# A change to a kernel

A Trainium2 kernel in Tile. Each change is traced through the code before it is run; then its result is given, and at the end why.

## The inputs

From the reference program:

~~~python
D_MODEL = 1024
BATCH = 1
SEQ = 256
DEPTH = 1
HEAD_DIM = 64
NSA_HEADS = 8
NSA_KV_GROUPS = 2
NSA_REP = NSA_HEADS // NSA_KV_GROUPS
CMP_BLOCK = 32
CMP_STRIDE = 16
CMP_HIDDEN = 128
SLC_BLOCK = 64
SLC_TOP = 16
NSA_WINDOW = 512
NSA_QBLOCK = 64
FORCE_SCORE = 1.0e4
DIL_CONFIGS = ((128, 1), (512, 4), (2048, 16))
DIL_GROUPS = 3
DIL_HEADS_PER_GROUP = 4
DIL_HEADS = DIL_GROUPS * DIL_HEADS_PER_GROUP
DIL_QBLOCK = 128
D_FF = 2816
CONV_WIDTH = 3
RMS_EPS = 1e-6
NEG_INF = -1e30
D_IN = (NSA_HEADS * HEAD_DIM + 6 * NSA_KV_GROUPS * HEAD_DIM + 3 * NSA_HEADS
        + 3 * DIL_HEADS * HEAD_DIM + 2 * D_MODEL)
kernel_name = "hybrid_nsa_dilated_gated_merge"
_drawn_inputs = setup_inputs
def setup_inputs(seed: int = 0) -> dict:
    key = jax.random.key(seed)
    ks = jax.random.split(key, 20)
    f = jnp.float32
    dh = HEAD_DIM
    def nrm(k, shape, scale):
        return jax.random.normal(k, shape, f) * scale
    return {
        "x": jax.random.normal(ks[0], (BATCH, SEQ, D_MODEL), f),
        "g_mix": 1.0 + nrm(ks[1], (DEPTH, D_MODEL), 0.01),
        "w_in": nrm(ks[2], (DEPTH, D_MODEL, D_IN), D_MODEL ** -0.5),
        "pe_cmp_k": nrm(ks[3], (DEPTH, CMP_BLOCK, dh), 0.1),
        "w_cmp_k1": nrm(ks[4], (DEPTH, CMP_BLOCK * dh, CMP_HIDDEN), (CMP_BLOCK * dh) ** -0.5),
        "w_cmp_k2": nrm(ks[5], (DEPTH, CMP_HIDDEN, dh), CMP_HIDDEN ** -0.5),
        "pe_cmp_v": nrm(ks[6], (DEPTH, CMP_BLOCK, dh), 0.1),
        "w_cmp_v1": nrm(ks[7], (DEPTH, CMP_BLOCK * dh, CMP_HIDDEN), (CMP_BLOCK * dh) ** -0.5),
        "w_cmp_v2": nrm(ks[8], (DEPTH, CMP_HIDDEN, dh), CMP_HIDDEN ** -0.5),
        "w_proj_nsa": nrm(ks[9], (DEPTH, NSA_HEADS * dh, D_MODEL), (NSA_HEADS * dh) ** -0.5),
        "w_proj_dil": nrm(ks[10], (DEPTH, DIL_HEADS_PER_GROUP * dh, D_MODEL), (DIL_HEADS_PER_GROUP * dh) ** -0.5),
        "w_out": nrm(ks[11], (DEPTH, D_MODEL, D_MODEL), D_MODEL ** -0.5),
        "g_ffn": 1.0 + nrm(ks[12], (DEPTH, D_MODEL), 0.01),
        "w_up": nrm(ks[13], (DEPTH, D_MODEL, 2 * D_FF), D_MODEL ** -0.5),
        "conv_w": nrm(ks[14], (DEPTH, CONV_WIDTH, D_FF), CONV_WIDTH ** -0.5),
        "conv_b": nrm(ks[15], (DEPTH, D_FF), 0.01),
        "w_down": nrm(ks[16], (DEPTH, D_FF, D_MODEL), D_FF ** -0.5),
        "g_final": 1.0 + nrm(ks[17], (D_MODEL,), 0.01),
    }
def setup_inputs(seed=0):
    import zlib
    import numpy as np
    out = dict(_drawn_inputs(seed))
    spreads = {}
    factors = {'g_mix': 8.0,
     'pe_cmp_k': 8.0,
     'pe_cmp_v': 9.743,
     'g_ffn': 30.866,
     'conv_b': 41.613,
     'g_final': 33.064}
    for name, (base, spread) in spreads.items():
        noise = np.random.default_rng([zlib.crc32(name.encode()), seed]).standard_normal(out[name].shape)
        drawn = base * np.exp(spread * noise) if base else spread * noise
        out[name] = __import__('jax').numpy.asarray(drawn.astype(out[name].dtype))
    for name, factor in factors.items():
        out[name] = (out[name] * factor).astype(out[name].dtype)
    return out
~~~

## The kernel

This version passes the check below.

~~~python
from contextlib import ExitStack
import numpy as np
import concourse.bass as bass
import concourse.bacc as bacc
import concourse.masks as masks
import concourse.tile as tile
from concourse import mybir
from concourse.bass_utils import run_bass_kernel_spmd
F32 = mybir.dt.float32
F32R = mybir.dt.float32r
I32 = mybir.dt.int32
AF = mybir.ActivationFunctionType
OP = mybir.AluOpType
PSUM = bass.MemoryType.PSUM
S = 256
D = 1024
DFF = 2816
NF = DFF // 256
DIN = 5656
LAG = 2
CHUNKS = (1, 1, 2, 2, 2)
SHARED = {7: 1024, 8: 1024, 9: 1024, 11: 1024, 25: 1024, 26: 1024, 27: 1024, 28: 1024}
EPS = 1e-6
BIG = 1e30
UW = 2240
SLOPE_A = [float(s) for s in (2.0 ** (-8.0 * np.arange(1, 9) / 8)).astype(np.float32)]
SLOPE_B = [float(s) for s in (2.0 ** (-8.0 * np.arange(1, 13) / 12)).astype(np.float32)]
INS = ["x", "g_mix", "w_in", "pe_cmp_k", "w_cmp_k1", "w_cmp_k2", "pe_cmp_v", "w_cmp_v1", "w_cmp_v2",
       "w_proj_nsa", "w_proj_dil", "w_out", "g_ffn", "w_up", "conv_w", "conv_b", "w_down", "g_final"]
def blocks(w):
    def kc(m, *rng):
        m = m.reshape(m.shape[0] // 128, 128, m.shape[1]).transpose(1, 0, 2)
        return np.concatenate([m[:, :, c0:c1] for c0, c1 in rng], axis=2)
    wi, wu, wd = w["w_in"][0], w["w_up"][0], w["w_down"][0]
    b = [kc(wi, (512, 768)), kc(wi, (768, 896), (1024, 1152)), kc(wi, (896, 1024), (1152, 1304)),
         None, kc(w["w_cmp_k1"][0], (0, 128)), None, kc(w["w_cmp_v1"][0], (0, 128))]
    for i in range(2):
        b[3 + 2 * i] = kc(wi, *[(h * 64, h * 64 + 64) for h in (2 * i, 2 * i + 4, 2 * i + 1, 2 * i + 5)])
    b += [kc(wi, (c, c + 256)) for c in range(1304, DIN, 256)]
    pn = w["w_proj_nsa"][0].reshape(2, 4, 64, D).transpose(1, 0, 2, 3).reshape(512, D)
    b += [kc(pn, (0, 512)), kc(w["w_proj_dil"][0], (0, D)), kc(pn, (512, 1024))]
    b += [kc(w["w_out"][0], (c, c + 256)) for c in range(0, D, 256)]
    for j in range(NF + LAG):
        if j < NF:
            b += [kc(wu, (c, c + 256)) for c in (j * 256, DFF + j * 256)]
        if j >= LAG:
            b.append(kc(wd[(j - LAG) * 256:(j - LAG + 1) * 256], (0, D)))
    return [m.reshape(128, -1) for m in b]
def small(w):
    def t(v):
        return v.reshape(-1, 128).T
    return np.concatenate([t(w["g_mix"]), t(w["g_ffn"]), t(w["conv_b"]), t(w["conv_w"]), t(w["pe_cmp_k"]),
                           t(w["pe_cmp_v"]), w["w_cmp_k2"][0], w["w_cmp_v2"][0]], axis=1)
class Unit:
    def __init__(self, n, mm, evac=None, split=None, pre=None):
        self.n, self.mm, self.evac, self.split, self.pre = n, mm, evac, split, pre
        self.raw = self.hi = self.lo = None
def build(ctx, tc, a, out):
    nc = tc.nc
    V, A, P, T = nc.vector, nc.scalar, nc.gpsimd, nc.tensor
    const = ctx.enter_context(tc.tile_pool(name="const", bufs=1))
    wraw = ctx.enter_context(tc.tile_pool(name="wraw", bufs=3))
    wsp = ctx.enter_context(tc.tile_pool(name="wsp", bufs=3))
    ps = ctx.enter_context(tc.tile_pool(name="ps", bufs=2, space=PSUM))
    ctx.enter_context(tc.manual_schedule())
    def pd(shape, tag="d"):
        return ps.tile([128] + shape, F32, name="ps_" + tag, tag=tag, bufs=1 if tag == "s" else 2)
    xT = const.tile([128, 8, S], F32, name="xT")
    sm_ = const.tile([128, 264], F32, name="small")
    ident = const.tile([128, 128], F32, name="ident")
    masks.make_identity(nc, ident)
    cst = const.tile([128, 4], F32, name="cst")
    V.memset(cst[:, 0:2], -0.5)
    V.memset(cst[:, 2:3], 1.0 / D)
    V.memset(cst[:, 3:4], EPS)
    nhalf, inv_d, epsc = cst[:, 0:2], cst[:, 2:3], cst[:, 3:4]
    units = []
    def split_tiles(u):
        u.hi = wsp.tile([128, UW], F32R, name="whi", tag="hi")
        u.lo = wsp.tile([128, UW], F32R, name="wlo", tag="lo")
    def split_hi(u, c0=0, c1=None):
        c1 = c1 or u.n
        A.activation(u.hi[:, c0:c1], u.raw[:, c0:c1], AF.Copy)
    def split_lo(u, c0=0, c1=None, eng=None):
        c1 = c1 or u.n
        (eng or V).tensor_sub(u.lo[:, c0:c1], u.raw[:, c0:c1], u.hi.bitcast(F32)[:, c0:c1])
    def split_range(u, c0, c1):
        split_hi(u, c0, c1)
        split_lo(u, c0, c1)
    def hi_of(i):
        if 2 <= i < len(units):
            split_tiles(units[i])
            (units[i].split or (split_hi, split_lo))[0](units[i])
    def lo_of(i):
        if 2 <= i < len(units):
            if i in SHARED:
                split_lo(units[i], 0, SHARED[i])
                split_lo(units[i], SHARED[i], 2048, P)
                return
            (units[i].split or (split_hi, split_lo))[1](units[i])
    def load_range(u, c0, c1, q=None):
        (q or nc.sync).dma_start(u.raw[:, c0:c1], bass.AP(tensor=a["wts"].tensor, offset=a["wts"].offset + u.off + c0,
                                                          ap=[[u.n, 128], [1, c1 - c0]]))
    def load_unit(u):
        u.raw = wraw.tile([128, UW], F32, name="raw", tag="raw")
        load_range(u, 0, u.n)
    def parts(groups, w_stationary=True, start=True, stop=True):
        banks = set()
        for (bank, po, ks) in groups:
            for (wh, wl, xh, xl) in ks:
                for x in (xh, xl):
                    l, r = (wh, x) if w_stationary else (x, wh)
                    T.matmul(po, l, r, start=start and bank not in banks, stop=False, skip_group_check=True)
                    banks.add(bank)
        for (bank, po, ks) in groups:
            for n, (wh, wl, xh, xl) in enumerate(ks):
                l, r = (wl, xh) if w_stationary else (xh, wl)
                T.matmul(po, l, r, start=False, stop=stop and n == len(ks) - 1, skip_group_check=True)
    def w3(u, k):
        n = u.n // k
        return (u.hi[:, :u.n].rearrange("p (k c) -> p k c", k=k),
                u.lo[:, :u.n].rearrange("p (k c) -> p k c", k=k))
    hTh = const.tile([128, 8, S], F32R, name="hTh")
    hTl = const.tile([128, 8, S], F32R, name="hTl")
    G1, G2, CB, peT = sm_[:, 0:8], sm_[:, 8:16], sm_[:, 16:38], sm_[:, 104:136]
    w2 = sm_[:, 136:264].rearrange("p (i c) -> p i c", i=2)
    def CW(w, t):
        return sm_[:, 38 + 22 * w + t:39 + 22 * w + t]
    def split_x(kt, g):
        A.activation(hTh[:, kt], xT[:, kt], AF.Copy, scale=g[:, kt:kt + 1])
        V.scalar_tensor_tensor(hTl[:, kt], xT[:, kt], g[:, kt:kt + 1], hTh.bitcast(F32)[:, kt],
                               op0=OP.mult, op1=OP.subtract)
    def mean_sq(acc, tag):
        p = pd([2], tag)
        for t in range(2):
            T.matmul(p[:, t:t + 1], acc[:, t * 128:(t + 1) * 128], inv_d, start=True, stop=True)
        return p
    def rstd_of(p, name):
        rs = const.tile([128, 2], F32, name=name)
        A.activation(rs, p, AF.Identity, bias=epsc)
        P.tensor_tensor(out=rs, in0=rs, in1=nhalf, op=OP.pow)
        return rs
    def rows_of(rs, name, tag):
        p = pd([S], tag)
        for t in range(2):
            T.matmul(p[:, t * 128:(t + 1) * 128], rs[:, t:t + 1].to_broadcast([128, 128]), ident,
                     start=True, stop=True)
        R = const.tile([128, S], F32, name=name)
        A.activation(R, p, AF.Copy)
        return R
    def bc(R, n):
        return R[:, None, :].to_broadcast([128, n, R.shape[-1]])
    st = ExitStack()
    att = st.enter_context(tc.tile_pool(name="att", bufs=1))
    qa = att.tile([128, 4, S], F32, name="qa")
    Vn = att.tile([128, 2, 280], F32, name="Vn")
    qb = att.tile([128, 6, S], F32, name="qb")
    kb = att.tile([128, 6, S], F32, name="kb")
    vb = att.tile([128, 2, 3, 256], F32, name="vb")
    QS = att.tile([128, 8, S], F32R, name="QS")
    KH = att.tile([128, 2, 2, S], F32R, name="KH")
    KL = att.tile([128, 2, S], F32R, name="KL")
    XC = att.tile([128, 4, 520], F32R, name="XC", tag="MB")
    gates = att.tile([128, 2, 24], F32, name="gates")
    oah = att.tile([128, 4, S], F32R, name="oah")
    oal = att.tile([128, 4, S], F32R, name="oal")
    obh = att.tile([128, 2, S], F32R, name="obh")
    obl = att.tile([128, 2, S], F32R, name="obl")
    rt = {}
    def mmT(u, tiles, k, xh, xl, tag="d"):
        p = pd([len(tiles), S], tag)
        wh, wl = w3(u, k)
        parts([(0, p[:, i], [(wh[:, kt, c * 128:c * 128 + 128], wl[:, kt, c * 128:c * 128 + 128], xh[:, kt], xl[:, kt])
                             for kt in range(k)]) for i, c in enumerate(tiles)])
        return p
    def mm_plain(u):
        u.p = mmT(u, [0, 1], 8, hTh, hTl)
    def mm_chunks(chunks, hooks=()):
        def f(u):
            hk = dict(hooks)
            u.p = pd([2, S])
            wh, wl = w3(u, 8)
            k0 = 0
            for n in chunks:
                for q, (l, r) in enumerate(((wh, hTh), (wl, hTh), (wh, hTl))):
                    for i in range(2):
                        for kt in range(k0, k0 + n):
                            T.matmul(u.p[:, i], l[:, kt, i * 128:i * 128 + 128], r[:, kt],
                                     start=kt == 0 and i == 0 and q == 0, stop=kt == 7 and q == 2,
                                     skip_group_check=True)
                k0 += n
                if k0 in hk:
                    hk[k0]()
        return f
    def mm_nat(u, n):
        wh, wl = w3(u, 8)
        if 2 * n <= 512:
            p = pd([2, n])
            u.p = [p[:, 0], p[:, 1]]
        else:
            p = pd([2, 512], "s")
            u.p = [p[:, 0, :n], p[:, 1, :n]]
        parts([(t if 2 * n > 512 else 0, u.p[t],
                [(wh[:, kt], wl[:, kt], hTh[:, kt, t * 128:t * 128 + 128], hTl[:, kt, t * 128:t * 128 + 128])
                 for kt in range(8)]) for t in range(2)], False)
    xr = {}
    def ev_cmp(u):
        R = rt["R"]
        t = att.tile([128, 2, 2, 128], F32, name="E", tag="E", bufs=2)
        f = att.tile([128, 4, 256], F32, name="PT", tag="PT", bufs=2)
        for i in range(2):
            p = u.p[:, i].rearrange("p (s two) -> p two s", two=2)
            Rv = R.rearrange("p (s two) -> p two s", two=2)
            for g in range(2):
                for par in range(2):
                    V.tensor_tensor(out=t[par * 64:par * 64 + 64, i, g, :], in0=p[g * 64:g * 64 + 64, par],
                                    in1=Rv[g * 64:g * 64 + 64, par], op=OP.mult)
            for hf in range(2):
                P.tensor_tensor(out=f[:, 2 * i + hf].rearrange("p (c m) -> p c m", m=8),
                                in0=t[:, i].rearrange("p g (c m) -> p (g c) m", m=8),
                                in1=peT[:, None, i * 16 + hf * 8:i * 16 + hf * 8 + 8].to_broadcast([128, 32, 8]),
                                op=OP.add)
        xr["f"] = f
    def split_cmp(i):
        f = xr["f"][:, 2 * i:2 * i + 2]
        hi, lo = XC[:, 2 * i:2 * i + 2, 0:256], XC[:, 2 * i:2 * i + 2, 256:512]
        A.activation(hi, f, AF.Copy)
        P.tensor_sub(lo, f, XC.bitcast(F32)[:, 2 * i:2 * i + 2, 0:256])
    def mm_first(u):
        split_tiles(units[2])
        split_range(units[2], 0, 1120)
        ps_ = [pd([2, S]) for _ in range(2)]
        k0 = 0
        for n in CHUNKS:
            for v in range(2):
                u = units[v]
                u.p = ps_[v]
                wh, wl = w3(u, 8)
                for q, (l, r) in enumerate(((wh, hTh), (wl, hTh), (wh, hTl))):
                    for i in range(2):
                        for kt in range(k0, k0 + n):
                            T.matmul(u.p[:, i], l[:, kt, i * 128:i * 128 + 128], r[:, kt],
                                     start=kt == 0 and i == 0 and q == 0, stop=kt == 7 and q == 2,
                                     skip_group_check=True)
                if k0 + n == 8 and v == 0:
                    norm1()
                    split_range(units[2], 1120, 2240)
            k0 += n
    units.append(Unit(2048, mm_first, ev_cmp))
    def ev_k(dst, lo, n=2, scale=None):
        def f(u):
            if scale is None:
                V.tensor_tensor(out=dst[:, lo:lo + n], in0=u.p, in1=bc(rt["R"], n), op=OP.mult)
            else:
                V.scalar_tensor_tensor(dst[:, lo:lo + n], u.p, scale, bc(rt["R"], n), op0=OP.mult, op1=OP.mult)
        return f
    def norm1():
        p = mean_sq(rt["acc1"], "o")
        rt["rs"] = rstd_of(p, "rs")
    def ev_ka(u):
        k = att.tile([128, 2, S], F32, name="E", tag="E", bufs=2)
        V.tensor_tensor(out=k, in0=u.p, in1=bc(rt["R"], 2), op=OP.mult)
        for g in range(2):
            h = slice(g * 64, g * 64 + 64)
            o = slice(64 - g * 64, 128 - g * 64)
            A.activation(KH[h, g], k[h], AF.Copy)
            V.tensor_sub(KL[h], k[h], KH.bitcast(F32)[h, g])
            A.activation(KH[o, g], k[h], AF.Copy)
    units.append(Unit(2048, lambda u: None, ev_ka))
    def w1_parts(u, i):
        dst = (u.hi, u.lo)[i]
        r = u.raw[:, i * 1024:i * 1024 + 1024].rearrange("p (m c) -> p m c", m=8)
        return [x[:, :2048].rearrange("p (m h c) -> p m h c", m=8, h=2) for x in (dst, dst.bitcast(F32))] + [r]
    def w1_hi(u):
        for i in range(2):
            d, _, r = w1_parts(u, i)
            A.activation(d[:, :, 0], r, AF.Copy)
    def w1_lo(u):
        for i in range(2):
            d, h, r = w1_parts(u, i)
            (P if i else V).tensor_sub(d[:, :, 1], r, h[:, :, 0])
    def mm_w1(i):
        def f(u):
            if i == 0:
                rt["ph"] = pd([2, 2, 128])
            p = rt["ph"]
            for m in range(16):
                w = (u.hi, u.lo)[m // 8][:, :2048].rearrange("p (m c) -> p m c", m=8)
                o = (m // 8) * 8 + m % 8
                x = XC[:, 2 * i + m // 8, o:o + 505:8]
                T.matmul(p[0:64, i].rearrange("p h c -> p (h c)"), x, w[:, m % 8], start=m == 0, stop=m == 15,
                         skip_group_check=True)
        return f
    def ev_v(u):
        for t in range(2):
            A.activation(Vn[:, t, :], u.p[t], AF.Copy, scale=rt["rs"][:, t:t + 1])
    def gates_of():
        A.activation(gates, Vn[:, :, 256:280], AF.Exp, scale=-1.0)
        V.tensor_scalar(gates, gates, 1.0, None, op0=OP.add)
        V.reciprocal(gates, gates)
    units.append(Unit(2240, lambda u: mm_nat(u, 280), ev_v))
    def q_parts(i):
        for g in range(2):
            h = slice(g * 64, g * 64 + 64)
            o = slice(64 - g * 64, 128 - g * 64)
            q = slice(g * 4 + 2 * i, g * 4 + 2 * i + 2)
            A.activation(QS[h, q], qa[h, 2 * i:2 * i + 2], AF.Copy)
            V.tensor_sub(QS[o, q], qa[h, 2 * i:2 * i + 2], QS.bitcast(F32)[h, q])
    units.append(Unit(2048, mm_plain, ev_k(qa, 0, scale=-0.125)))
    units.append(Unit(2048, mm_w1(0), split=(w1_hi, w1_lo)))
    units.append(Unit(2048, mm_plain, ev_k(qa, 2, scale=-0.125)))
    units.append(Unit(2048, mm_w1(1), split=(w1_hi, w1_lo)))
    for i in range(3):
        units.append(Unit(2048, mm_plain, ev_k(qb, 2 * i, scale=-0.125)))
    for i in range(3):
        units.append(Unit(2048, mm_plain, ev_k(kb, 2 * i)))
    def ev_vb(i):
        def f(u):
            for t in range(2):
                A.activation(vb[:, t, i, :], u.p[t], AF.Copy, scale=rt["rs"][:, t:t + 1])
        return f
    for i in range(3):
        units.append(Unit(2048, lambda u: mm_nat(u, 256), ev_vb(i)))
    ML = {}
    def ev_ml(i):
        def f(u):
            ab = i // 4
            if i % 4 == 0:
                ML[ab] = att.tile([128, 8, S], F32, name="ML%d" % ab, tag="MA" if ab == 0 else "MB")
            ev_k(ML[ab], 2 * (i % 4))(u)
        return f
    for i in range(8):
        units.append(Unit(2048, mm_plain, ev_ml(i)))
    mixh, mixl = [], []
    def mix_out(i, h):
        if h == 0:
            mixh.append(att.tile([128, 4, S], F32R, name="mixh", tag="E", bufs=2))
            mixl.append(att.tile([128, 4, S], F32R, name="mixl", tag="PT", bufs=2))
        hs = slice(4 * i + 2 * h, 4 * i + 2 * h + 2)
        ho = slice(2 * h, 2 * h + 2)
        m = ML[0][:, hs]
        V.tensor_tensor(out=m, in0=m, in1=ML[1][:, hs], op=OP.add)
        A.activation(mixh[i][:, ho], m, AF.Copy)
        V.tensor_sub(mixl[i][:, ho], m, mixh[i].bitcast(F32)[:, ho])
    def mm_pd(u):
        for h in range(4):
            p = mmT(u, [2 * h, 2 * h + 1], 2, obh, obl, "do"[h % 2])
            mB = ML[1][:, 2 * h:2 * h + 2]
            V.tensor_tensor(out=mB, in0=p, in1=mB, op=OP.mult)
            if h % 2:
                mix_out(0, h // 2)
    def mm_pn(i):
        def f(u):
            for h in range(2):
                p = mmT(u, [2 * h, 2 * h + 1], 4, oah, oal)
                m = ML[0][:, 4 * i + 2 * h:4 * i + 2 * h + 2]
                V.tensor_tensor(out=m, in0=p, in1=m, op=OP.mult)
                if i:
                    mix_out(1, h)
        return f
    units.append(Unit(2048, mm_pn(0)))
    units.append(Unit(2048, mm_pd))
    units.append(Unit(2048, mm_pn(1)))
    def mm_out(u):
        u.p = pd([2, S], "o")
        wh, wl = w3(u, 8)
        for k in range(4):
            for q, (l, r) in enumerate(((wh, mixh), (wl, mixh), (wh, mixl))):
                for i in range(2):
                    for kt in (2 * k, 2 * k + 1):
                        T.matmul(u.p[:, i], l[:, kt, i * 128:i * 128 + 128], r[kt // 4][:, kt % 4],
                                 start=kt == 0 and i == 0 and q == 0, stop=k == 3 and q == 2, skip_group_check=True)
    def ev_out(c):
        def f(u):
            x = xT[:, 2 * c:2 * c + 2]
            V.tensor_tensor(out=x, in0=x, in1=u.p, op=OP.add)
            for k in range(2):
                split_x(2 * c + k, G2)
            if c == 0:
                rt["sqs"] = att.tile([128, 4, 2, S], F32, name="sqs", tag="MA")
            sq = rt["sqs"][:, c]
            P.tensor_tensor(out=sq, in0=x, in1=x, op=OP.mult)
            if c:
                P.tensor_tensor(out=sq, in0=sq, in1=rt["sq"], op=OP.add)
            rt["sq"] = sq
            if c == 3:
                rt["acc2"] = const.tile([128, S], F32, name="acc2")
                P.tensor_tensor(out=rt["acc2"], in0=sq[:, 0], in1=sq[:, 1], op=OP.add)
        return f
    for c in range(4):
        units.append(Unit(2048, mm_out, ev_out(c)))
    ffn = {}
    def ev_u(j):
        def f(u):
            f_ = ffn["pool"]
            U = f_.tile([128, 2, S + 2], F32, name="U", tag="U", bufs=2)
            V.memset(U[:, :, 0:2], 0.0)
            V.tensor_tensor(out=U[:, :, 2:], in0=u.p, in1=bc(rt["R2"], 2), op=OP.mult)
            C = f_.tile([128, 2, S], F32, name="C", tag="C", bufs=2)
            for c in range(2):
                t = 2 * j + c
                A.activation(C[:, c], U[:, c, 2:], AF.Identity, scale=CW(2, t), bias=CB[:, t:t + 1])
            for w in (1, 0):
                for c in range(2):
                    t = 2 * j + c
                    V.scalar_tensor_tensor(C[:, c], U[:, c, w:w + S], CW(w, t), C[:, c], op0=OP.mult, op1=OP.add)
            ffn["C", j] = C
        return f
    def pre_g(j):
        def f(u):
            C = ffn["C", j]
            A.activation(C, C, AF.Gelu_apprx_tanh)
            V.tensor_tensor(out=C, in0=C, in1=bc(rt["R2"], 2), op=OP.mult)
        return f
    def ev_g(j):
        def f(u):
            f_ = ffn["pool"]
            M = f_.tile([128, 2, S], F32, name="M", tag="M", bufs=2)
            V.tensor_tensor(out=M, in0=u.p, in1=ffn["C", j], op=OP.mult)
            ffn["M", j] = M
        return f
    def post_g(j):
        def f():
            f_ = ffn["pool"]
            M = ffn["M", j]
            h = f_.tile([128, 2, S], F32R, name="ah", tag="ah", bufs=4)
            l = f_.tile([128, 2, S], F32R, name="al", tag="al", bufs=4)
            A.activation(h, M, AF.Copy)
            V.tensor_sub(l, M, h.bitcast(F32))
            ffn["a", j] = (h, l)
        return f
    def mm_down_part(u, j, tcs):
        wh, wl = w3(u, 2)
        h, l = ffn["a", j]
        parts([((t, ch), ffn["y"][t][ch],
                [(wh[:, kt, ch * 512:ch * 512 + 512], wl[:, kt, ch * 512:ch * 512 + 512],
                  h[:, kt, t * 128:t * 128 + 128], l[:, kt, t * 128:t * 128 + 128]) for kt in range(2)])
               for (t, ch) in tcs], False, start=j == 0, stop=j == NF - 1)
    def mm_down(j):
        def f(u):
            if j == 0:
                s2 = pd([2, 512], "s")
                ta = pd([512], "t")
                tb = pd([512], "t")
                ffn["y"] = [[s2[:, 0], s2[:, 1]], [ta, tb]]
            if j < NF - 2:
                mm_down_part(u, j, [(t, ch) for t in range(2) for ch in range(2)])
        return f
    def norm2():
        rt["rs2"] = rstd_of(mean_sq(rt["acc2"], "o"), "rs2")
    def mm_up(j, o):
        def f(u):
            if j == 0 and o == 0:
                mm_chunks((6, 2))(u)
            elif j == 0:
                mm_chunks((4, 4), [(4, norm2)])(u)
            else:
                u.p = mmT(u, [0, 1], 8, hTh, hTl, "do"[j % 2])
        return f
    NFIRST = len(units)
    downs = [Unit(2048, mm_down(j)) for j in range(NF)]
    for j in range(NF + LAG):
        if j < NF:
            units.append(Unit(2048, mm_up(j, 0), ev_u(j)))
            units.append(Unit(2048, mm_up(j, 1), ev_g(j), pre=pre_g(j)))
        if j >= LAG:
            units.append(downs[j - LAG])
    off = 0
    for u in units:
        u.off = off
        off += 128 * u.n
    tabs = {}
    base = att.tile([128, 256], F32, name="base")
    pen = att.tile([128, 4, 256], F32, name="pen")
    def tables_pool1():
        P.iota(base, pattern=[[-1, 256]], base=128, channel_multiplier=1, allow_small_or_imprecise_dtypes=True)
        P.memset(pen[:, 0:2], 0.0)
        P.affine_select(out=pen[:, 0:2], in_=pen[:, 0:2], pattern=[[0, 2], [-1, 256]], compare_op=OP.is_ge, fill=BIG,
                        base=128, channel_multiplier=1)
    def tables_pool2():
        TC = att.tile([128, 2, 4, 2, 16], F32, name="TC")
        cb = att.tile([128, 2, 16], F32, name="cb")
        P.iota(cb, pattern=[[128, 2], [-16, 16]], base=-31, channel_multiplier=1, allow_small_or_imprecise_dtypes=True)
        P.affine_select(out=pen[:, 1], in_=pen[:, 1], pattern=[[1, 256]], compare_op=OP.is_ge, fill=BIG,
                        base=0, channel_multiplier=-1)
        bi = att.tile([128, 257], I32, name="bi", tag="TB", bufs=2)
        P.iota(bi[:, 0:256], pattern=[[-1, 256]], base=256, channel_multiplier=1)
        P.iota(bi[:, 256:257], pattern=[[0, 1]], base=0, channel_multiplier=1)
        for j in range(4):
            for g in range(2):
                P.tensor_scalar(TC[:, :, j, g, :], cb, SLOPE_A[g * 4 + j], None, op0=OP.mult)
        for t in range(2):
            P.affine_select(out=TC[:, t].rearrange("p j g c -> p (j g) c"), in_=TC[:, t].rearrange("p j g c -> p (j g) c"),
                            pattern=[[0, 8], [-16, 16]], compare_op=OP.is_ge, fill=BIG, base=128 * t - 31,
                            channel_multiplier=1)
        TA = att.tile([128, 8, 256], F32, name="TA", tag="MA")
        tabs.update(TC=TC, TA=TA, cb=cb, bi=bi)
    def tables_dve():
        M01 = att.tile([128, 2, 16], F32, name="M01")
        V.tensor_scalar(M01, tabs["cb"], 0.0, None, op0=OP.is_ge)
        pi = att.tile([128, 512], I32, name="pi", tag="TB", bufs=2)
        bi = tabs["bi"]
        for i, r in enumerate((4, 16)):
            V.tensor_scalar(pi[:, i * 256:i * 256 + 256], bi[:, 0:256], r - 1, None, op0=OP.bitwise_and)
        V.tensor_scalar(pen[:, 2:4].rearrange("p a b -> p (a b)"), pi, 0.0, BIG, op0=OP.is_gt, op1=OP.mult)
        mg = att.tile([128, 2], F32, name="mg")
        pj = att.tile([128, 1], I32, name="pj")
        V.tensor_scalar(pj, bi[:, 256:257], 16, None, op0=OP.bitwise_and)
        V.tensor_scalar(mg[:, 0:1], pj, 0.0, None, op0=OP.is_equal)
        V.tensor_scalar(mg[:, 1:2], pj, 0.0, None, op0=OP.is_gt)
        tabs.update(M01=M01, mg=mg)
    def tables_pool3():
        P.affine_select(out=pen[:, 2:4], in_=pen[:, 2:4], pattern=[[0, 2], [-1, 256]], compare_op=OP.is_ge, fill=BIG,
                        base=128, channel_multiplier=1)
    def table(out, slope, kind):
        V.scalar_tensor_tensor(out, base, slope, pen[:, kind], op0=OP.mult, op1=OP.add)
    def nsa_tables(j):
        for h in (j, j + 4):
            table(tabs["TA"][:, h], SLOPE_A[h], 0)
    cmp_ = {}
    def cmp_sum():
        S2 = att.tile([64, 2, 128], F32, name="S2", tag="c1")
        p = rt["ph"][0:64]
        A.activation(S2, p[:, :, 0], AF.Copy)
        V.tensor_tensor(out=S2, in0=p[:, :, 1], in1=S2, op=OP.add)
        cmp_["S2"] = S2
    def cmp_fold():
        cmp_["cm"] = pd([512], "o")
        p = cmp_["cm"][:, 0:64].rearrange("p (i c) -> p i c", i=2)
        for i in range(2):
            T.matmul(p[:, i], cmp_["S2"][:, i], tabs["E2"], start=True, stop=True)
    def cmp_gelu():
        w = att.tile([128, 3, 64], F32, name="gl")
        x, y, e = w[:, 0], w[:, 1], w[:, 2]
        A.activation(x, cmp_["cm"][:, 0:64], AF.Copy)
        V.tensor_tensor(out=y, in0=x, in1=x, op=OP.mult)
        V.tensor_scalar(y, y, 0.044715, 1.0, op0=OP.mult, op1=OP.add)
        V.tensor_tensor(out=y, in0=y, in1=x, op=OP.mult)
        V.tensor_scalar(y, y, -50.0, None, op0=OP.max)
        A.activation(e, y, AF.Exp, scale=-2.0 * float(np.sqrt(2.0 / np.pi)))
        V.tensor_scalar(e, e, 1.0, None, op0=OP.add)
        V.reciprocal(e, e)
        hk = att.tile([128, 32], F32, name="hk")
        hv = att.tile([128, 4, 32], F32, name="hv")
        V.tensor_tensor(out=hk, in0=x[:, 0:32], in1=e[:, 0:32], op=OP.mult)
        V.tensor_tensor(out=hv, in0=x[:, None, 32:64].to_broadcast([128, 4, 32]),
                        in1=e[:, None, 32:64].to_broadcast([128, 4, 32]), op=OP.mult)
        cmp_["hk"], cmp_["hv"] = hk, hv
    def cmp_kv():
        p = cmp_["cm"][:, 64:224]
        for g in range(2):
            T.matmul(p[g * 64:g * 64 + 64, 0:32], w2[:, 0, :], cmp_["hk"], start=True, stop=True)
        T.matmul(p[:, 64:128], cmp_["hv"].rearrange("p r c -> p (r c)"), w2[:, 1, :], start=True, stop=True)
        cmp_["pkv"] = p
    def cmp_kv_ev():
        p = cmp_["pkv"]
        kc = cmp_["kc"]
        for g in range(2):
            V.tensor_copy(kc[g * 64:g * 64 + 64, g * 16:g * 16 + 16], p[g * 64:g * 64 + 64, g * 16:g * 16 + 16])
        vc = att.tile([128, 2, 64], F32, name="vc")
        for g in range(2):
            V.tensor_scalar(vc[:, g, :], p[:, 64:128], tabs["mg"][:, g:g + 1], None, op0=OP.mult)
        cmp_["vc"] = vc
    class Cmp:
        def qk(self):
            p = cmp_["cm"][:, 256:512].rearrange("p (t j c) -> p t j c", t=2, j=4)
            for t in range(2):
                for j in range(4):
                    T.matmul(p[:, t, j], qa[:, j, t * 128:(t + 1) * 128], cmp_["kc"], start=True, stop=True)
            self.p = p
        def sm(self):
            E = att.tile([128, 2, 8, 16], F32, name="Ec", tag="c1")
            st_ = att.tile([128, 3, 2, 8], F32, name="cst")
            mn, dn, f = st_[:, 0], st_[:, 1], st_[:, 2]
            V.tensor_tensor(out=E, in0=self.p.rearrange("p t j (g c) -> p t (j g) c", g=2),
                            in1=tabs["TC"].rearrange("p t j g c -> p t (j g) c"), op=OP.add)
            V.tensor_reduce(out=mn, in_=E, op=OP.min, axis=mybir.AxisListType.X)
            V.tensor_tensor(out=E, in0=E, in1=mn[:, :, :, None].to_broadcast([128, 2, 8, 16]), op=OP.subtract)
            A.activation(E, E, AF.Exp, scale=-1.0)
            self.E, self.dn, self.f = E, dn, f
        def sm2(self):
            E, dn, f = self.E, self.dn, self.f
            for t in range(2):
                V.tensor_tensor(out=E[:, t], in0=E[:, t], in1=tabs["M01"][:, t, None, :].to_broadcast([128, 8, 16]),
                                op=OP.mult)
            V.tensor_reduce(out=dn, in_=E, op=OP.add, axis=mybir.AxisListType.X)
            V.tensor_scalar(dn, dn, 1e-30, None, op0=OP.max)
            V.reciprocal(dn, dn)
            for t in range(2):
                V.tensor_tensor(out=f[:, t].rearrange("p (j g) -> p j g", g=2),
                                in0=dn[:, t].rearrange("p (j g) -> p j g", g=2),
                                in1=gates[:, t].rearrange("p (g j b) -> p j g b", g=2, j=4)[:, :, :, 0], op=OP.mult)
            V.tensor_tensor(out=E, in0=E, in1=f[:, :, :, None].to_broadcast([128, 2, 8, 16]), op=OP.mult)
        def tr(self):
            p = pd([S], "t")
            for t in range(2):
                T.transpose(p[:, t * 128:(t + 1) * 128], self.E[:, t].rearrange("p h c -> p (h c)"), ident)
            self.pt = p
        def te(self):
            pT = att.tile([128, S], F32, name="pcT")
            V.tensor_copy(pT, self.pt)
            cmp_["pT"] = pT
        def pv(self):
            pass
        def fin(self):
            pass
    oA, oB = {}, {}
    class Nsa:
        def __init__(self, j, t):
            self.j, self.t, self.nk = j, t, 128 * (t + 1)
        def qk(self):
            j, t, nk = self.j, self.t, self.nk
            self.s = pd([2, 512], "s")
            for g in range(2):
                o = self.s[:, g, :2 * nk].rearrange("p (b k) -> p b k", b=2)
                q = QS[:, g * 4 + j, t * 128:(t + 1) * 128]
                h = slice(g * 64, g * 64 + 64)
                T.matmul(o, q, KH[:, g, :, :nk], start=True, stop=False)
                T.matmul(o, q[h], KL[h, :, :nk], start=False, stop=True)
        def sm(self):
            j, t, nk = self.j, self.t, self.nk
            E = att.tile([128, 1024], F32, name="E", tag="E", bufs=2)
            self.E = E[:, :4 * nk].rearrange("p (a k) -> p a k", a=4)
            st_ = att.tile([128, 12], F32, name="ast", tag="ast", bufs=2)
            mn, dn, f = st_[:, 0:4], st_[:, 4:8], st_[:, 8:12]
            if t == 1 and j:
                nsa_tables(j)
            for g in range(2):
                for b in range(2):
                    i = 2 * g + b
                    V.tensor_tensor_reduce(out=self.E[:, i], in0=self.s[:, g, b * nk:(b + 1) * nk],
                                           in1=tabs["TA"][:, g * 4 + j, 256 - nk:256], scale=1.0, scalar=3e38,
                                           op0=OP.add, op1=OP.min, accum_out=mn[:, i:i + 1])
            for i in range(4):
                A.activation(self.E[:, i], self.E[:, i], AF.Exp, bias=mn[:, i:i + 1], scale=-1.0,
                             accum_out=dn[:, i:i + 1])
            self.st = st_
        def sm2(self):
            j, t, nk = self.j, self.t, self.nk
            dn, f = self.st[:, 4:8], self.st[:, 8:12]
            V.tensor_scalar(dn, dn, 1e-30, None, op0=OP.max)
            V.reciprocal(dn, dn)
            gt = gates[:, t].rearrange("p (g j b) -> p g j b", g=2, j=4)[:, :, j, 1:3]
            V.tensor_tensor(out=f.rearrange("p (g b) -> p g b", g=2), in0=dn.rearrange("p (g b) -> p g b", g=2),
                            in1=gt, op=OP.mult)
            for i in range(4):
                V.tensor_scalar(self.E[:, i], self.E[:, i], f[:, i:i + 1], None, op0=OP.mult)
        def tr(self):
            n = self.nk // 128
            self.pt = []
            sl = [(g, b, k) for k in range(n) for b in range(2) for g in range(2)]
            for q in range(n):
                p = pd([4, 128], "t")
                for i, (g, b, k) in enumerate(sl[4 * q:4 * q + 4]):
                    T.transpose(p[:, i], self.E[:, 2 * g + b, k * 128:(k + 1) * 128], ident)
                self.pt.append(p)
        def te(self):
            n = self.nk // 128
            self.PT = att.tile([128, 8, 128], F32, name="PT", tag="PT", bufs=2)
            for q in range(n):
                if q == 0:
                    A.activation(self.PT[:, 0:4], self.pt[0], AF.Copy)
                else:
                    V.tensor_copy(self.PT[:, 4:8], self.pt[1])
        def pv(self):
            j, t = self.j, self.t
            if t == 1:
                oA[j] = pd([S], "o")
            n = self.nk // 128
            i = 0
            for k in range(n):
                for b in range(2):
                    for g in range(2):
                        T.matmul(oA[j][g * 64:g * 64 + 64, t * 128:(t + 1) * 128],
                                 Vn[:, k, b * 128 + g * 64:b * 128 + g * 64 + 64], self.PT[:, i],
                                 start=t == 1 and i < 2, stop=False, skip_group_check=True)
                        i += 1
            if t == 0 and j:
                cmp_pv(j)
        def fin(self):
            if self.t == 0 and self.j:
                nsa_out(self.j)
    def cmp_pv(j):
        T.matmul(oA[j], cmp_["vc"][j * 32:j * 32 + 32].rearrange("p g d -> p (g d)"),
                 cmp_["pT"][j * 32:j * 32 + 32, :], start=False, stop=True, skip_group_check=True,
                 tile_position=(j * 32, 0))
    def nsa_out(j):
        A.activation(oah[:, j], oA[j], AF.Copy)
        V.tensor_sub(oal[:, j], oA[j], oah.bitcast(F32)[:, j])
    class Dil:
        def __init__(self, s, t):
            self.s, self.t, self.nk = s, t, 128 * (t + 1)
        def qk(self):
            s, t, nk = self.s, self.t, self.nk
            pf = pd([2, 512], "s")
            self.ps = pf.rearrange("p b c -> p (b c)")[:, :3 * nk].rearrange("p (g k) -> p g k", g=3)
            h = slice((s % 2) * 64, (s % 2) * 64 + 64)
            for g in range(3):
                T.matmul(self.ps[:, g], qb[h, 2 * g + s // 2, t * 128:(t + 1) * 128],
                         kb[h, 2 * g + s // 2, :nk], start=True, stop=True)
        def sm(self):
            s, t, nk = self.s, self.t, self.nk
            E = att.tile([128, 1024], F32, name="E", tag="E", bufs=2)
            self.E = E[:, :3 * nk].rearrange("p (g k) -> p g k", g=3)
            st_ = att.tile([128, 12], F32, name="ast", tag="ast", bufs=2)
            mn, dn = st_[:, 0:1], st_[:, 4:5]
            if t == 1:
                tabs["TB"] = att.tile([128, 3, 256], F32, name="TB", tag="TB", bufs=2)
                for g in range(3):
                    table(tabs["TB"][:, g], SLOPE_B[g * 4 + s], g + 1)
            V.tensor_tensor_reduce(out=self.E, in0=self.ps, in1=tabs["TB"][:, :, 256 - nk:256], scale=1.0,
                                   scalar=3e38, op0=OP.add, op1=OP.min, accum_out=mn)
            A.activation(self.E, self.E, AF.Exp, bias=mn, scale=-1.0, accum_out=dn)
            self.dn = dn
        def sm2(self):
            dn = self.dn
            V.tensor_scalar(dn, dn, 1e-30, None, op0=OP.max)
            V.reciprocal(dn, dn)
            V.tensor_scalar(self.E, self.E, dn, None, op0=OP.mult)
        def tr(self):
            n = self.nk // 128
            self.sl = [(g, k) for k in range(n) for g in range(3)]
            self.pt = []
            for i in range(0, len(self.sl), 4):
                p = pd([4, 128], "t")
                for q, (g, k) in enumerate(self.sl[i:i + 4]):
                    T.transpose(p[:, q], self.E[:, g, k * 128:(k + 1) * 128], ident)
                self.pt.append(p)
        def te(self):
            self.PT = att.tile([128, 8, 128], F32, name="PT", tag="PT", bufs=2)
            n = len(self.sl)
            A.activation(self.PT[:, 0:min(4, n)], self.pt[0][:, :min(4, n)], AF.Copy)
            if n > 4:
                V.tensor_copy(self.PT[:, 4:n], self.pt[1][:, :n - 4])
        def pv(self):
            s, t = self.s, self.t
            if s % 2 == 0 and t == 1:
                oB[s // 2] = pd([S], "o")
            o = oB[s // 2]
            h = slice((s % 2) * 64, (s % 2) * 64 + 64)
            for i, (g, k) in enumerate(self.sl):
                T.matmul(o[h, t * 128:(t + 1) * 128], vb[:, k, g, s * 64:s * 64 + 64], self.PT[:, i],
                         start=i == 0, stop=i == len(self.sl) - 1, skip_group_check=True)
        def fin(self):
            if self.s % 2 and self.t == 0:
                j = self.s // 2
                A.activation(obh[:, j], oB[j], AF.Copy)
                V.tensor_sub(obl[:, j], oB[j], obh.bitcast(F32)[:, j])
    LA = 5
    loaded = 3
    u0, u1 = units[0], units[1]
    def load_to(n):
        nonlocal loaded
        while loaded < min(n, len(units)):
            load_unit(units[loaded])
            loaded += 1
    for u in (u0, u1):
        u.raw = wraw.tile([128, UW], F32, name="raw", tag="raw")
        split_tiles(u)
    wm = att.tile([128, 512], F32, name="PT", tag="PT", bufs=2)
    V.memset(wm, 0.0)
    nc.scalar.dma_start(sm_, a["small"])
    pre = att.tile([128, 1], F32, name="pre")
    A.activation(pre, wm[:, 0:1], AF.Exp)
    pw = pd([512], "t")
    for n in (512, 512):
        T.matmul(pw[:, :n], wm[:, :128], wm[:, :n], start=True, stop=True)
    k0 = 0
    for n in CHUNKS:
        nc.sync.dma_start(xT[:, k0:k0 + n], a["xT"][:, k0:k0 + n])
        for u in (u0, u1):
            load_range(u, k0 * 256, (k0 + n) * 256)
        k0 += n
    kc0 = att.tile([128, 32], F32, name="kc0")
    V.memset(kc0, 0.0)
    cmp_["kc"] = kc0
    for i in range(4):
        V.memset(XC.bitcast(F32)[:, i, 512:520], 0.0)
    E2 = att.tile([64, 32], F32, name="E2")
    V.tensor_tensor(out=E2, in0=ident[0:64, 0:32], in1=ident[0:64, 32:64], op=OP.add)
    tabs["E2"] = E2
    tables_pool1()
    units[2].raw = wraw.tile([128, UW], F32, name="raw", tag="raw")
    for c in (0, 1120):
        load_range(units[2], c, c + 1120)
    sq1 = att.tile([128, 8, S], F32, name="sq1", tag="MA")
    k0 = 0
    for n in CHUNKS:
        for kt in range(k0, k0 + n):
            split_x(kt, G1)
        for u in (u0, u1):
            split_range(u, k0 * 256, (k0 + n) * 256)
        k0 += n
    for c in range(4):
        q = sq1[:, 2 * c:2 * c + 2]
        P.tensor_tensor(out=q, in0=xT[:, 2 * c:2 * c + 2], in1=xT[:, 2 * c:2 * c + 2], op=OP.mult)
        if c:
            P.tensor_tensor(out=q, in0=q, in1=sq1[:, 2 * c - 2:2 * c], op=OP.add)
    rt["acc1"] = sq1[:, 0]
    P.tensor_tensor(out=rt["acc1"], in0=sq1[:, 6], in1=sq1[:, 7], op=OP.add)
    items = {9: [Cmp()]}
    seq = [Nsa(j, t) for j in range(4) for t in (1, 0)] + [Dil(s, t) for s in range(4) for t in (1, 0)]
    for n, it in enumerate(seq):
        items.setdefault(6 + n, []).append(it)
    def at(i):
        return items.get(i, [])
    post = []
    for i, u in enumerate(units):
        load_to(i + LA)
        for it in at(i - 3):
            it.fin()
        for it in at(i - 2):
            it.te()
        for it in at(i - 1):
            it.sm()
        if i == 8:
            cmp_gelu()
        if i != 1:
            lo_of(i + 1)
        for it in at(i - 1):
            it.sm2()
        if i == 4:
            q_parts(0)
        if i == 5:
            gates_of()
        if i == 7:
            cmp_sum()
        if i == 9:
            cmp_kv_ev()
        if i == 12:
            nsa_out(0)
        if i in (23, 24):
            m = ML[i - 23]
            A.activation(m, m, AF.Sigmoid)
        if i == NFIRST:
            st.close()
            ffn["pool"] = ctx.enter_context(tc.tile_pool(name="ffn", bufs=1))
            gf = ffn["pool"].tile([128, D], F32, name="gf")
            nc.scalar.dma_start(gf, bass.AP(tensor=a["g_final"].tensor, offset=a["g_final"].offset,
                                            ap=[[0, 128], [1, D]]))
            X = ffn["pool"].tile([128, 2, D], F32, name="X")
            sq = ffn["pool"].tile([128, 512], F32, name="sq")
        if 24 <= i <= 26:
            hi_of(i + 2)
        u.mm(u)
        if i == 1:
            rt["R"] = rows_of(rt["rs"], "R", "o")
            u0.evac(u0)
        if not 24 <= i <= 26 and i:
            hi_of(i + 2)
        if i == 1:
            u1.evac(u1)
            split_cmp(0)
            split_cmp(1)
        if i == 4:
            tables_pool2()
            nsa_tables(0)
        if i == 8:
            tables_dve()
            tables_pool3()
        if i == 9:
            q_parts(1)
        if i == NFIRST + 1:
            rt["R2"] = rows_of(rt["rs2"], "R2", "o")
            units[NFIRST].evac(units[NFIRST])
        if post:
            post.pop()()
        if u.pre:
            u.pre(u)
        if u.evac and i not in (0, 1, NFIRST):
            u.evac(u)
        if u.pre:
            post.append(post_g(len([q for q in units[:i] if q.pre])))
        for it in at(i - 2):
            it.pv()
        for it in at(i - 1):
            it.tr()
        for it in at(i):
            it.qk()
        if i == 7:
            cmp_fold()
        if i == 8:
            cmp_kv()
        if i == 11:
            cmp_pv(0)
        if i - NFIRST in (4, 5, 6, 9):
            q = min(i - NFIRST - 4, 3)
            t, h = q // 2, q % 2
            p = pd([512], "o")
            for c in range(4):
                T.transpose(p[:, c * 128:c * 128 + 128], xT[:, 4 * h + c, t * 128:(t + 1) * 128], ident)
            A.activation(X[:, t, h * 512:(h + 1) * 512], p, AF.Copy)
    ss3 = const.tile([128, 5], F32, name="ss3")
    rs3 = const.tile([128, 2], F32, name="rs3")
    nss = 0
    for ch in range(2):
        for t in range(2):
            for j in (NF - 2, NF - 1):
                mm_down_part(downs[j], j, [(t, ch)])
            r = rs3[:, t:t + 1]
            w = 256 if ch and t else 512
            cols = range(ch * 512, ch * 512 + 512, w)
            for c in cols:
                xs = X[:, t, c:c + w]
                V.tensor_tensor(out=xs, in0=xs, in1=ffn["y"][t][ch][:, c % 512:c % 512 + w], op=OP.add)
            for c in cols:
                ss = ss3[:, nss:nss + 1]
                nss += 1
                xs = X[:, t, c:c + w]
                if c == 768:
                    V.tensor_tensor_reduce(out=sq[:, w:2 * w], in0=xs, in1=xs, scale=1.0 / D, scalar=0.0,
                                           op0=OP.mult, op1=OP.add, accum_out=ss)
                else:
                    A.activation(sq[:, :w], xs, AF.Square, scale=1.0 / 32, accum_out=ss)
                P.tensor_tensor(out=r, in0=r if ch else epsc, in1=ss, op=OP.add)
            if ch:
                P.tensor_tensor(out=r, in0=r, in1=nhalf[:, 0:1], op=OP.pow)
            for c in cols:
                xs = X[:, t, c:c + w]
                V.tensor_tensor(out=xs, in0=xs, in1=gf[:, c:c + w], op=OP.mult)
            if ch:
                o = out[0, t * 128:(t + 1) * 128]
                c = 384 if t else 640
                V.tensor_scalar(X[:, t, c:], X[:, t, c:], r, None, op0=OP.mult)
                nc.sync.dma_start(o[:, c:], X[:, t, c:])
                A.activation(X[:, t, :c], X[:, t, :c], AF.Copy, scale=r)
                (nc.scalar if t else nc.sync).dma_start(o[:, :c], X[:, t, :c])
def kernel(**inputs):
    nc = bacc.Bacc("TRN2", target_bir_lowering=False, num_devices=1)
    arrays, aps = {}, {}
    w = {name: np.asarray(inputs[name]) for name in INS}
    laid = {"xT": np.ascontiguousarray(w["x"][0].T.reshape(8, 128, S).transpose(1, 0, 2)),
            "small": np.ascontiguousarray(small(w)),
            "wts": np.concatenate([b.reshape(-1) for b in blocks(w)]),
            "g_final": np.ascontiguousarray(w["g_final"])}
    for name, v in laid.items():
        arrays[f"in_{name}_dram"] = v
        aps[name] = nc.dram_tensor(f"in_{name}_dram", v.shape, mybir.dt.from_np(v.dtype), kind="ExternalInput").ap()
    out = nc.dram_tensor("out_0_dram", (1, S, D), F32, kind="ExternalOutput").ap()
    with tile.TileContext(nc) as tc, ExitStack() as ctx:
        build(ctx, tc, aps, out)
    r = run_bass_kernel_spmd(nc, [arrays], core_ids=[0])
    return r.results[0]["out_0_dram"]
~~~

## The check

Each version is built for the chip and then run in the instruction-level simulator with its race detector on. The run must end, and the outputs must be finite and agree with the reference within bounds. A version can fail by a data race, a semaphore race, a deadlock, NaN or inf, wrong values, a read of memory that it has not written, or a refusal by the build. The simulator fills memory that was never written with NaN and refuses most reads of bytes that still belong to an earlier tile. Tile gives a tile its slot at its first write; tiles of one tag take their slots in the order in which the code first writes them, while other ready work may be reordered; a deadlock over slots is found when the kernel is built. The race detector takes semaphore waits and drains, with what follows from them, as order. Queue order serves between TensorE's matmuls and transposes, except in the row-tile case below; on another engine it does not order a compute instruction's write after an earlier compute instruction's read, whatever the distance. It also counts as data races, when nothing orders them, two engines on one PSUM bank and 32-partition quadrant, reads included; two matmuls from different row tiles of one tiling mode into one bank and quadrant; and two Pool instructions in which different Q7 cores both read or both write the same 16 partitions, the cores being counted from each operand's start partition. A wait on an engine's compute instruction covers its earlier compute instructions. Most reads of SBUF or PSUM bytes last written under another tensor's name are refused, padding included.

## Change 1, to the kernel above

~~~diff
--- before.py
+++ after.py
@@ -25,6 +25,7 @@
 UW = 2240
 SLOPE_A = [float(s) for s in (2.0 ** (-8.0 * np.arange(1, 9) / 8)).astype(np.float32)]
 SLOPE_B = [float(s) for s in (2.0 ** (-8.0 * np.arange(1, 13) / 12)).astype(np.float32)]
+DIL = [((0, 0), (2, 0)), ((1, 0), (0, 1)), ((2, 1), (1, 1)), ((0, 2), (2, 2)), ((1, 2), (0, 3)), ((2, 3), (1, 3))]
 INS = ["x", "g_mix", "w_in", "pe_cmp_k", "w_cmp_k1", "w_cmp_k2", "pe_cmp_v", "w_cmp_v1", "w_cmp_v2",
        "w_proj_nsa", "w_proj_dil", "w_out", "g_ffn", "w_up", "conv_w", "conv_b", "w_down", "g_final"]
 def blocks(w):
@@ -36,7 +37,10 @@
          None, kc(w["w_cmp_k1"][0], (0, 128)), None, kc(w["w_cmp_v1"][0], (0, 128))]
     for i in range(2):
         b[3 + 2 * i] = kc(wi, *[(h * 64, h * 64 + 64) for h in (2 * i, 2 * i + 4, 2 * i + 1, 2 * i + 5)])
-    b += [kc(wi, (c, c + 256)) for c in range(1304, DIN, 256)]
+    for c in (1304, 2072):
+        cols = [(c + (4 * g + s) * 64, c + (4 * g + s) * 64 + 64) for pair in DIL for g, s in pair]
+        b += [kc(wi, *cols[i:i + 4]) for i in (0, 4, 8)]
+    b += [kc(wi, (c, c + 256)) for c in range(2840, DIN, 256)]
     pn = w["w_proj_nsa"][0].reshape(2, 4, 64, D).transpose(1, 0, 2, 3).reshape(512, D)
     b += [kc(pn, (0, 512)), kc(w["w_proj_dil"][0], (0, D)), kc(pn, (512, 1024))]
     b += [kc(w["w_out"][0], (c, c + 256)) for c in range(0, D, 256)]
@@ -611,12 +615,13 @@
         def qk(self):
             j, t, nk = self.j, self.t, self.nk
             self.s = pd([2, 512], "s")
+            o = [self.s[:, g, :2 * nk].rearrange("p (b k) -> p b k", b=2) for g in range(2)]
+            q = [QS[:, g * 4 + j, t * 128:(t + 1) * 128] for g in range(2)]
             for g in range(2):
-                o = self.s[:, g, :2 * nk].rearrange("p (b k) -> p b k", b=2)
-                q = QS[:, g * 4 + j, t * 128:(t + 1) * 128]
+                T.matmul(o[g], q[g], KH[:, g, :, :nk], start=True, stop=False)
+            for g in range(2):
                 h = slice(g * 64, g * 64 + 64)
-                T.matmul(o, q, KH[:, g, :, :nk], start=True, stop=False)
-                T.matmul(o, q[h], KL[h, :, :nk], start=False, stop=True)
+                T.matmul(o[g], q[g][h], KL[h, :, :nk], start=False, stop=True)
         def sm(self):
             j, t, nk = self.j, self.t, self.nk
             E = att.tile([128, 1024], F32, name="E", tag="E", bufs=2)
@@ -694,10 +699,11 @@
             s, t, nk = self.s, self.t, self.nk
             pf = pd([2, 512], "s")
             self.ps = pf.rearrange("p b c -> p (b c)")[:, :3 * nk].rearrange("p (g k) -> p g k", g=3)
-            h = slice((s % 2) * 64, (s % 2) * 64 + 64)
-            for g in range(3):
-                T.matmul(self.ps[:, g], qb[h, 2 * g + s // 2, t * 128:(t + 1) * 128],
-                         kb[h, 2 * g + s // 2, :nk], start=True, stop=True)
+            for g in (0, 2, 1):
+                i = [(g, s) in pair for pair in DIL].index(True)
+                h = DIL[i].index((g, s)) * 64
+                T.matmul(self.ps[:, g], qb[h:h + 64, i, t * 128:(t + 1) * 128], kb[h:h + 64, i, :nk],
+                         start=True, stop=True)
         def sm(self):
             s, t, nk = self.s, self.t, self.nk
             E = att.tile([128, 1024], F32, name="E", tag="E", bufs=2)
~~~

### Trace

1. The hunks in order.
- Hunk 1 adds the list `DIL`: six pairs of (g, s), one pair per 128-column tile.
- Hunk 2 changes `blocks`: the six blocks for dilated q (from column 1304) and k (from 2072) are gathered head by head in `DIL` order. Blocks from 2840 on keep the old form. It touches the DRAM tensor `wts` and the contents of `qb` and `kb`.
- Hunk 3 reorders the four matmuls of `Nsa.qk` into `self.s` (tag "s", `[2, 512]` fp32, two banks).
- Hunk 4 changes `Dil.qk`: order g = 0, 2, 1, tile index `i` and partition base `h` from `DIL`, output `self.ps` in tag "s".

2. Does `DIL` cover every head once? Group 0 has (0,0), (0,1), (0,2), (0,3). Group 1 has (1,0), (1,1), (1,2), (1,3). Group 2 has (2,0), (2,1), (2,2), (2,3). That is twelve distinct entries, so `.index(True)` always finds a pair.

3. Block count and size. The old line gave (5656 − 1304)/256 = 17 blocks. The new code gives 3 + 3 + (5656 − 2840)/256 = 6 + 11 = 17. Each `kc(wi, *cols[i:i + 4])` holds four ranges of 64 columns over 8 k-tiles, which is 2048 per partition and matches `Unit(2048, ...)`. The q range ends at 1304 + 768 = 2072 and the k range at 2072 + 768 = 2840. The offsets `u.off` are unchanged.

4. Do host layout and reads agree? `cols` is in pair order, so block 0 holds pairs 0 and 1, block 1 pairs 2 and 3, block 2 pairs 4 and 5. `mmT(u, [0, 1], ...)` takes columns `c * 128:c * 128 + 128` as tile c, and `ev_k(qb, 2 * i)` writes tiles 2i and 2i+1. So `qb[:, i]` holds `DIL[i][0]` on partitions 0–63 and `DIL[i][1]` on 64–127; `kb` is the same. The head column `(4 * g + s) * 64` equals the old position (2g + s//2)·128 + (s%2)·64 = 256g + 64s. Example: (2,1) sits in pair 2, first place, so i = 2, h = 0; `cols[4]` is that head, first in block 1, tile 2, partitions 0–63. `vb`, `SLOPE_B[g * 4 + s]` and `TB[:, g]` still go by g, and so does `self.ps[:, g]`. The values line up.

5. Writers before reads. `qb` is written by units 7–9 and `kb` by units 10–12. The first `Dil` item is n = 8, issued at i = 14. All six tiles are written by then, whatever `i` is read.

6. Hunk 3, accumulation bits. `o[0]` lies in bank 0 of the tile and `o[1]` in bank 1, each 2·nk ≤ 512 columns. The Trainium skill, page "PSUM — Partial Sum Buffer", states that a first matmul clears the written-bits only of the bank that holds its output. The order is start on bank 0, start on bank 1, add on bank 0, add on bank 1. The second start leaves bank 0 alone, so both sums are complete.

7. Hunk 3, row tiles. The two adds, `q[0][0:64]` with `KL[0:64]` and `q[1][64:128]` with `KL[64:128]`, are now adjacent and come from different row tiles. They write bank 0 and bank 1, so the rule on different row tiles in one bank is not met. Within one bank the pair is a 128-row matmul and a 64-row matmul, which are different tiling modes and fall outside the check's clause "of one tiling mode". Neighbours: `tr` before it writes tag "t", and the next unit writes tag "d".

8. Hunk 4, the lookup by hand, as (i, h).
- s = 0: g0 (0, 0), g2 (0, 64), g1 (1, 0).
- s = 1: g0 (1, 64), g2 (2, 0), g1 (2, 64).
- s = 2: g0 (3, 0), g2 (3, 64), g1 (4, 0).
- s = 3: g0 (4, 64), g2 (5, 0), g1 (5, 64).
In each item g0 and g1 share a row tile and g2 uses the other one. In the old code all three used one `h`.

9. Banks for t = 1, nk = 256. `self.ps` is the flat 1024 columns cut to `3 * nk` = 768. Group 0 writes columns 0–255 and group 1 writes 256–511, both in bank 0. Group 2 writes 512–767, in bank 1. Bank 0 sees one row tile only and bank 1 the other. The first trip, `Dil(0, 1)` at i = 14, has no conflict.

10. Banks for t = 0, nk = 128. Now `3 * nk` = 384: group 0 writes columns 0–127, group 1 128–255, group 2 256–383, bytes 0–1535, all in bank 0. The output has 128 partitions, so all four quadrants are written by each matmul. `Dil(0, 0)` at i = 15 issues g0 from rows 0–63, g2 from rows 64–127, g1 from rows 0–63, back to back, each with 64 contraction rows and 128 output partitions, so one tiling mode. The last trip, `Dil(3, 0)` at i = 21, issues rows 64, 0, 64 into the same bank. The Trainium skill, page "TensorE: Matmul & The Clock Gate", takes the row tile from the partition where the operands start, and describes matmuls of different row groups as running concurrently. The PSUM page says different row tiles may not access one bank at the same time and that software must synchronise them.

11. Does anything order these three? All write one PSUM tile `pf`, on one engine, at disjoint columns, so there is no data dependence between them. Tile gives two TensorE instructions queue order only, and the check says queue order does not serve across row tiles. No wait, drain or instruction of another engine lies between the three `T.matmul` calls. Their waits on the earlier readers of the "s" slot precede the group and do not separate g0 from g2. The pair g0, g2 in bank 0 is unordered.

12. Does the builder refuse this instead? The printed lines hold no such test, and the Trainium skill does not say that a build step rejects it. Operands are legal: `qb[h:h + 64]` and `kb[h:h + 64]` start on the same partition, 0 or 64, in SBUF fp32, with fp32 PSUM output. Each matmul has `start=True, stop=True` and overwrites its own columns; cleared bits leave the others' data in place, so simulated values would be right.

13. Remaining places. No tile, tag or pool size changes, so space and slot order are as before. No block with waits is removed.

14. Weighing. Layout, values, initialisation and hunk 3 close. One fault stands: in `Dil.qk` with t = 0, matmuls from two 64-row tiles write one bank and quadrant with only queue order between them. It arises from the code shape on every schedule, first at `Dil(0, 0)`, i = 15. The forecast is that the race detector reports it as a PSUM bank conflict.

Verdict before the run: it fails with a data race (chance of passing: 7 in 100).

### Result

The version failed with a data race.

~~~text
PsumBankConflict: PSUM bank conflict (core 0): PE WRITE(ps_s_1522) and the earlier PE WRITE(ps_s_1522) both use PSUM bank 6, partitions 0-31, and nothing orders them: the earlier instruction is PE instruction #867 and engine PE is only synchronized with PE instructions through #807. PSUM collision: two Tensor Engine matmuls from different row tiles (stationary operands at SBUF partitions 0 and 64, tiling mode 64x128) write the same PSUM bank quadrant (partitions 0-127 and 0-127) without ordering. The PE array runs different row tiles of one tiling mode concurrently; on trn2 this is NRT error 1004 (PSUM_COLLISION) at 4 or more fp32 columns per matmul and silently wrong sums at 1-2 columns.
Prior Instruction I-1523 :  PE Matmult out=[dt.float32@ps_s_1522_set:[[1024, 128], [1, 128]]] in=[dt.float32@kb_88_set:[[1536, 64], [1, 128]], dt.float32@qb_87_set:[[1536, 64], [1, 128]]] start_tensor_calc=True stop_tensor_calc=True tile_size=(64, 128) tile_position=(0, 0) 
Current Instruction I-1524 :  PE Matmult out=[dt.float32@ps_s_1522_set+256:[[1024, 128], [1, 128]]] in=[dt.float32@kb_88_set+98304:[[1536, 64], [1, 128]], dt.float32@qb_87_set+98304:[[1536, 64], [1, 128]]] start_tensor_calc=True stop_tensor_calc=True tile_size=(64, 128) tile_position=(64, 0) 
~~~

## Trying a fix

Steps 10 and 11 found it. I-1523 is g0 from row 0 and I-1524 is g2 from row 64, at column 256 of ps_s_1522, still in bank 6. The repair must keep g2 in the tile's second bank for t = 0 too.

~~~diff
--- before.py
+++ after.py
@@ -699,5 +699,5 @@
             s, t, nk = self.s, self.t, self.nk
             pf = pd([2, 512], "s")
-            self.ps = pf.rearrange("p b c -> p (b c)")[:, :3 * nk].rearrange("p (g k) -> p g k", g=3)
+            self.ps = pf.rearrange("p b c -> p (b c)")[:, :768].rearrange("p (g k) -> p g k", g=3)[:, :, :nk]
             for g in (0, 2, 1):
                 i = [(g, s) in pair for pair in DIL].index(True)
~~~

With a fixed step of 256, t = 0 writes columns 0–127, 256–383 and 512–639, so g0 and g1 share bank 0 and one row tile while g2 alone uses bank 1. For t = 1 nothing changes. The reduce now reads PSUM with gaps, as it already reads `TB`; it touches written columns only. No tile grows. The remaining risk is a later fault that the early stop hid. Chance of passing: 93 in 100.

The patched version passed the check.

The patched version passed, so the bank conflict is gone and no later fault appeared; it was not run on a chip. The patch cures the fault by moving g = 2 to the second bank for t = 0, and adds no order. The "must" before the patch is too strong: any form that leaves no two unordered row tiles of one tiling mode in one bank and quadrant would do. The change loses nothing: the order g = 0, 2, 1 and the head layout stay. The code shows no other place to mend. Hunk 3 passed along with the rest; no run tested it alone.

## Why change 1 failed

The deciding rule is in the message and on the PSUM page that step 10 names: different row tiles of one tiling mode may not write one bank and quadrant unordered. By the check, queue order does not serve there. The packed view stood in the passing kernel, protected by one `h` per item, `(s % 2) * 64`. A chip would be harmed too: message and page both give error 1004 at 4 or more fp32 columns (not run).

The trace in hindsight. The forecast was right, by the right cause. Steps 10 and 11 decided it, and both hold. The result settles step 12's doubt: the build did not refuse the kernel. Hunk 3 stands unchanged in the patched version, which passed, so the checker found nothing against steps 6 and 7. Step 12's "simulated values would be right" was not tested: the failing run ended at the conflict. No second fault showed.

To carry over. When a change makes matmuls into one PSUM tile start from different operand partitions (here 0 and 64), compute each output's bank and quadrants for every value of the size in the view (here `nk` = 128 as well as 256), and check that no quadrant of a bank receives two row tiles of one tiling mode with only queue order between them.
